# Transformer layer with gated linear attention, spatial gating and gated feed-forward

A Trainium2 kernel in raw Bass, and a series of changes to it. Each change is traced through the code, then its result is given.

The kernel runs one layer on 512 rows of width 1024: normalised projections, an attention branch and a gating branch that are merged, and a feed-forward part most of whose blocks are multiplied in pairs by a seven-product scheme. The weight blocks stream through two `raw` slots, or through two `wp` slots in the pairs; Scalar rounds each block to a high part, GpSimd or Vector subtracts to get the low part, and the Tensor engine sums three products of high and low parts in eight PSUM banks. Vector and Scalar drain those banks and make the next operands in SBUF buffers at fixed offsets, many of which share bytes between phases. No framework orders anything: each engine has its own program, and named semaphores with running counts (`hi_ready`, `product_done`, `joined`, `acc_free` and others) carry the dependencies between engines. At the end Vector adds the last sums to `h`, scales the rows, and the sync engine stores them.

## The inputs

The reference program's inputs, by name, type and shape:

~~~text
x: float32 [1, 512, 1024]
norm1_w: float32 [1, 1024]
w_in: float32 [1, 1024, 7184]
b_in: float32 [1, 7184]
sgu_ln_w: float32 [1, 1024]
sgu_ln_b: float32 [1, 1024]
sgu_w: float32 [1, 8, 128, 128]
sgu_b: float32 [1, 8, 128]
w_gk2: float32 [1, 16, 512]
b_gk: float32 [1, 512]
gla_norm_w: float32 [1, 256]
w_branch_a: float32 [1, 1024, 1024]
w_branch_b: float32 [1, 1024, 1024]
w_out: float32 [1, 1024, 1024]
norm2_w: float32 [1, 1024]
w_ffn_gate: float32 [1, 1024, 2816]
w_ffn_up: float32 [1, 1024, 2816]
w_ffn_down: float32 [1, 2816, 1024]
final_norm_w: float32 [1024]
~~~

## The kernel

This version passes the check below. Parts that the changes do not touch are left out, as marked.

~~~python
from contextlib import ExitStack
import numpy as np
import concourse.bass as bass
from concourse import mybir
ALU = mybir.AluOpType
ACT = mybir.ActivationFunctionType
F32 = mybir.dt.float32
F32R = mybir.dt.float32r
BF16 = mybir.dt.bfloat16
U8 = mybir.dt.uint8
P = 128
SEQ = 512
D = 1024
TT = SEQ // P
KD = D // P
HEADS = 4
DK = 128
DV = 256
CHUNK = 64
NCH = SEQ // CHUNK
GROUPS = 8
LOWRANK = 16
DFF = 2816
KF = DFF // P
EPS = 1e-6
GATE_NORM = 16.0
KV_BANKS = (2, 3, 5)
BLK = 2048
HALF = 512
C_U, C_V, C_Q, C_K, C_VG, C_R, C_LR, C_GA, C_GB = 0, 1024, 2048, 2560, 3072, 4096, 5120, 5136, 6160
B_VG = 0
B_QK = 8
B_RU = 12
B_MERGE = 20
B_OUT = 36
B_FFN = 40
FFN_IT = DFF // 256
PAIRS = FFN_IT - 1
HT = SEQ // 2
DOWN_BLKS = KF // 2
B_DOWN = B_FFN + 2
N_BLKS = B_DOWN + DOWN_BLKS
SKIPPED = 2 * PAIRS
K_QK, K_LR, K_R, K_U, K_GA, K_GB, K_BGK, K_GN, K_N1, K_N2, K_END = 0, 8, 9, 17, 25, 33, 41, 45, 47, 55, 63
WARM_UP = 17
KB = 1024
BASE = 16512
def build(nc, x, x_t, wstream, w_lr, cols, vbias, lnw, lnb, sgub, sgu_wt, w_gk2, ident_d, causal_d, finalw, out):
    with ExitStack() as ctx:
        def sb(name, kb, shape, dtype=F32):
            return nc.alloc_sbuf_tensor_at(name, shape, dtype, offset=BASE + int(kb * KB))
        def sem(name):
            return ctx.enter_context(nc.semaphore(name))
        def at(p, k, o=0):
            i, c = p
            return c * k + o if i is None else i * (2 * k) + (c * k + o)
        raw = [sb(f"raw{s}", 8 * s, [P, BLK]) for s in range(2)]
# ... lines 58 to 88 left out
        yb_lo = sb("yb_lo", 160, [P, KD, SEQ], F32R)
        hx = sb("hx", 140, [P, KD, SEQ])
        tf = [sb(f"tf{n}", 124 + 4 * n, [P, 4, HT]) for n in range(4)]
        tb_hi = [sb(f"tb_hi{n}", 156 + 8 * n, [P, 4, HT], F32R) for n in range(3)]
        tb_lo = [sb(f"tb_lo{n}", 160 + 8 * n, [P, 4, HT], F32R) for n in range(3)]
        wp = [sb(f"wp{c}", 16 * c, [P, 2, KD, 2 * P]) for c in range(2)]
        SLOT = {"A11": 181, "S1": 189, "A22": 189, "S2": 197, "S4": 197, "S3": 32, "A12": 40}
        op_hi = {n: sb(f"{n}_hi", kb, [P, 2, 4, P], F32R) for n, kb in SLOT.items()}
        op_lo = {n: sb(f"{n}_lo", kb + 4, [P, 2, 4, P], F32R) for n, kb in SLOT.items()}
        sq_junk0 = sb("sq_junk0", 190, [P, D])
        sq_junk = sb("sq_junk", 160, [P, D])
        sq_junk2 = sb("sq_junk2", 176, [P, D])
        g = sb("g", 160, [P, HEADS, SEQ])
        cum = sb("cum", 168, [P, NCH, CHUNK])
        rest = sb("rest", 170, [P, NCH, CHUNK])
        expb = sb("expb", 172, [P, NCH, CHUNK])
        ah = [sb(f"ah{s}", 156 + 4 * s, [P, 2, SEQ], F32R) for s in range(2)]
        al = [sb(f"al{s}", 164 + 4 * s, [P, 2, SEQ], F32R) for s in range(2)]
        ken = sb("ken", 176, [P, TT, P])
        osq = sb("osq", 176, [P, SEQ])
        sct = sb("sct", 178, [P, TT, P])
        vst = sb("vst", 180, [P, TT, DV])
        vns = sb("vns", 184, [P, TT, DV])
        state = sb("state", 188, [P, TT - 1, DV])
        kx = sb("kx", 191, [P, TT, CHUNK])
# ... lines 114 to 143 left out
        acc = ctx.enter_context(nc.psum_tensor("acc", [P, 8, HALF], F32))
# ... lines 145 to 183 left out
            sem("branch_done"), sem("branch_free"), sem("prod_ready"), sem("msum_ready"), sem("mg_hi_ready"))
        gate_done, up_done, sil_ready, act_ready = sem("gate_done"), sem("up_done"), sem("sil_ready"), sem("act_ready")
        ah_ready, al_ready = sem("ah_ready"), sem("al_ready")
        k1_landed = [sem(f"k1_landed{c}") for c in range(2)]
        k2_landed = [sem(f"k2_landed{c}") for c in range(2)]
        a21_copied = sem("a21_copied")
        s_formed, op_high, s_low, plain_low = sem("s_formed"), sem("op_high"), sem("s_low"), sem("plain_low")
        t_formed, t_high, t_low = sem("t_formed"), sem("t_high"), sem("t_low")
        product_done, taken, joined = sem("product_done"), sem("taken"), sem("joined")
        silp_ready, pair_ready = sem("silp_ready"), sem("pair_ready")
        first_ms_ready = sem("first_ms_ready")
        h0_low = sem("h0_low")
        y_ready, y_stored = sem("y_ready"), sem("y_stored")
        block = ctx.enter_context(nc.Block())
        def wk(t, s):
            return t[s][:, :].rearrange("p (k n) -> p k n", k=KD)
        def wn(t, s):
            return t[s][:, :].rearrange("p (k n) -> p k n", k=2)
        @block.sync
        def _(sp):
            sp.dma_start(xw[:, 0:2, :], x_t[:, 0:2, :]).then_inc(xt_landed[0], 16)
            sp.dma_start(raw[0][:, 0:D], wstream[0][:, 0:D]).then_inc(first_half_landed, 16)
            sp.dma_start(raw[0][:, D:BLK], wstream[0][:, D:BLK]).then_inc(raw_landed[0], 16)
            sp.dma_start(xw[:, 2:4, :], x_t[:, 2:4, :]).then_inc(xt_landed[1], 16)
            sp.dma_start(raw[1][:, :], wstream[1]).then_inc(raw_landed[1], 16)
            for q in range(2, 4):
                sp.dma_start(xw[:, 2 * q:2 * q + 2, :], x_t[:, 2 * q:2 * q + 2, :]).then_inc(xt_landed[q], 16)
            sp.dma_start(swt[:, :, :], sgu_wt).then_inc(swt_landed, 16)
            for t in range(2):
                sp.dma_start(xn_in[:, t, :], x[t * P:(t + 1) * P, :]).then_inc(x_landed[t], 16)
            sp.wait_ge(block0_low, 1)
            with sp.Fori(1, B_DOWN // 2) as i:
                for s in range(2):
                    sp.wait_ge(hi_ready, i * 2 + (s - 1))
                    sp.wait_ge(lo_ready, i * 2 + (s - 1))
                    sp.dma_start(raw[s][:, :], wstream[bass.ds(i * 2 + s, 1)].rearrange("a p n -> (a p) n")
                                 ).then_inc(raw_landed[s], 16)
            def pair_weights(src, c):
                for hf, landed in enumerate((k1_landed[c], k2_landed[c])):
                    ks = slice(4 * hf, 4 * hf + 4)
                    sp.dma_start(wp[c][:, :, ks, :], src.rearrange("a p (k n) -> p a k n", k=KD)[:, :, ks, :]
                                 ).then_inc(landed, 16)
            def pair_read(p):
                sp.wait_ge(op_high, at(p, 7))
                sp.wait_ge(plain_low, at(p, 3))
                sp.wait_ge(s_formed, at(p, 4))
            sp.wait_ge(hi_ready, B_DOWN)
            sp.wait_ge(lo_ready, B_DOWN)
            pair_weights(wstream[B_DOWN:B_DOWN + 2], 0)
            sp.wait_ge(up_done, 2)
            pair_weights(wstream[B_DOWN + 2:B_DOWN + 4], 1)
            with sp.Fori(1, PAIRS // 2) as i:
                for c in range(2):
                    pair_read((i, c - 1))
                    pair_weights(wstream[bass.ds(i * 4 + (B_DOWN + 2 * c), 2)], c)
            pair_read((None, PAIRS - 1))
            for s in range(2):
                sp.dma_start(raw[s][:, :], wstream[B_DOWN + SKIPPED + s]).then_inc(raw_landed[s], 16)
            with sp.Fori(B_DOWN // 2 + 1, N_BLKS // 2) as i:
                for s in range(2):
                    sp.wait_ge(hi_ready, i * 2 + (s - 1))
                    sp.wait_ge(lo_ready, i * 2 + (s - 1))
                    sp.dma_start(raw[s][:, :], wstream[bass.ds(i * 2 + (SKIPPED + s), 1)].rearrange("a p n -> (a p) n")
                                 ).then_inc(raw_landed[s], 16)
            sp.wait_ge(hi_ready, N_BLKS - 2)
            sp.wait_ge(lo_ready, N_BLKS - 2)
            sp.dma_start(raw[0][:, :], wstream[N_BLKS + SKIPPED - 1]).then_inc(raw_landed[0], 16)
            for t in range(TT - 1):
                sp.wait_ge(y_ready, 2 * t + 2)
                sp.dma_start(out[t * P:(t + 1) * P, :], h[:, t, :]).then_inc(y_stored, 16)
            for hf in range(2):
                sp.wait_ge(y_ready, 2 * TT - 1 + hf)
                hs = slice(hf * HALF, (hf + 1) * HALF)
                sp.dma_start(out[(TT - 1) * P:TT * P, hs], h[:, TT - 1, hs]).then_inc(y_stored, 16)
            sp.wait_ge(y_stored, 16 * (TT + 1))
        @block.gpsimd
        def _(pool):
            def low(b, s, landed):
                pool.wait_ge(raw_landed[s], landed)
                pool.wait_ge(hi_ready, b + 1)
                pool.tensor_tensor(w_lo[s][:, :], raw[s][:, :], w_hi[s][:, :], ALU.subtract).then_inc(lo_ready, 1)
            pool.wait_ge(raw_landed[0], 16)
            pool.wait_ge(hi_ready, 1)
            pool.tensor_tensor(w_lo[0][:, D:BLK], raw[0][:, D:BLK], w_hi[0][:, D:BLK], ALU.subtract).then_inc(lo_ready, 1)
            low(1, 1, 16)
            pool.wait_ge(swt_landed, 16)
            pool.affine_select(out=swt[:, :, :], in_=swt[:, :, :], compare_op=ALU.is_ge, fill=0.0, base=0,
                               pattern=[[0, GROUPS], [1, P]], channel_multiplier=-1).then_inc(swt_masked, 1)
            with pool.Fori(1, B_FFN // 2) as i:
                for s in range(2):
                    low(i * 2 + s, s, i * 16 + 16)
            low(B_FFN, 0, 8 * B_FFN + 16)
            for hf in range(2):
                pool.wait_ge(xt_hi_ready, 4 + hf + 1)
                pool.tensor_tensor(xt_lo[:, 4 * hf:4 * hf + 4, 0:P], hx[:, 4 * hf:4 * hf + 4, 0:P],
                                   xt_hi[:, 4 * hf:4 * hf + 4, 0:P], ALU.subtract).then_inc(h0_low, 1)
            low(B_FFN + 1, 1, 8 * B_FFN + 16)
            def plain(name, c, ks, cs, high):
                pool.wait_ge(op_high, high)
                pool.tensor_tensor(op_lo[name][:, :, :, :], wp[c][:, :, ks, cs], op_hi[name][:, :, :, :], ALU.subtract
                                   ).then_inc(plain_low, 1)
            def a11_low(c, high):
                plain("A11", c, slice(0, 4), slice(0, P), high)
            def a12_low(c, high):
                plain("A12", c, slice(4, 8), slice(0, P), high)
            def a22_low(c, high):
                plain("A22", c, slice(4, 8), slice(P, 2 * P), high)
            def gated_pair(p):
                pool.wait_ge(silp_ready, at(p, 1))
                pool.tensor_tensor(act[:, bass.ds(at(p, 2), 2), :].rearrange("p a (h t) -> p (a h) t", h=2),
                                   silp[:, :, :], cq[:, :, 1, :], ALU.mult).then_inc(pair_ready, 1)
            def pair(p, c, first=False, last=False):
                a12_low(c, at(p, 7, (5 if first else 4) - 7))
                if not first:
                    gated_pair((p[0], p[1] - 1))
                a22_low(c, at(p, 7, 6 - 7))
                if not last:
                    a11_low(1 - c, at(p, 7, 1))
            a11_low(0, 1)
            pair((None, 1), 0, first=True)
            with pool.Fori(1, PAIRS // 2) as i:
                for c in (1, 0):
                    pair((i, 1 - c), c)
            pair((None, PAIRS), 1, last=True)
            pool.wait_ge(product_done, 7 * PAIRS - 3)
            low(B_DOWN, 0, 8 * B_DOWN + 16)
            gated_pair((None, PAIRS))
            low(B_DOWN + 1, 1, 8 * B_DOWN + 16)
            with pool.Fori(B_DOWN // 2 + 1, N_BLKS // 2) as i:
                for s in range(2):
                    low(i * 2 + s, s, i * 16 + 16)
            low(N_BLKS - 1, 0, 16 * (N_BLKS // 2 + 1))
        @block.scalar
        def _(a):
            a.dma_start(par[:, :], cols).then_inc(par_landed, 16)
            a.dma_start(ident[:, :], ident_d).then_inc(ident_landed, 16)
            def high(b, s, landed):
                a.wait_ge(raw_landed[s], landed)
                a.activation(w_hi[s][:, :], raw[s][:, :], ACT.Copy).then_inc(hi_ready, 1)
            def high2(b, s, used, n):
                a.wait_ge(used, n)
                high(b, s, (b - s) * 8 + 16)
            def stats(src, t, junk, n0):
                a.activation(junk[:, :], src, ACT.Square, accum_out=ms[:, t:t + 1]).then_inc(sq_sum, 1)
                a.wait_ge(sq_sum, n0 + t + 1)
                a.activation(sd[:, t:t + 1], ms[:, t:t + 1], ACT.Sqrt, bias=eps, scale=1.0 / D).then_inc(sd_ready, 1)
            def split_turned(t):
                for hf in range(2):
                    a.wait_ge(turned_w, 2 * t + hf + 1)
                    ks, ts = slice(4 * hf, 4 * hf + 4), slice(t * P, (t + 1) * P)
                    a.activation(xt_hi[:, ks, ts], hx[:, ks, ts], ACT.Copy).then_inc(xt_hi_ready, 1)
            def x_high(q):
                a.wait_ge(weighed, 2 * q + 2)
                a.activation(xw_hi[:, 2 * q:2 * q + 2, :], xw[:, 2 * q:2 * q + 2, :], ACT.Copy).then_inc(xw_hi_ready, 1)
            x_high(0)
            a.wait_ge(first_half_landed, 16)
            a.activation(w_hi[0][:, 0:D], raw[0][:, 0:D], ACT.Copy).then_inc(first_half_hi, 1)
            a.wait_ge(raw_landed[0], 16)
            a.activation(w_hi[0][:, D:BLK], raw[0][:, D:BLK], ACT.Copy).then_inc(hi_ready, 1)
            x_high(1)
            high(1, 1, 16)
# ... lines 345 to 364 left out
            a.wait_ge(row_done, 1)
            a.activation(rms_row[:, :], bank[0][:, :], ACT.Copy).then_inc(row_ready, 1)
            for q in range(4):
                a.wait_ge(xw_scaled, 2 * q + 2)
                a.activation(xt_hi[:, 2 * q:2 * q + 2, :], xw[:, 2 * q:2 * q + 2, :], ACT.Copy).then_inc(xt_hi_ready, 1)
            a.wait_ge(lr_landed, 16)
            a.activation(lr_w[:, :, :], lr_raw[:, :, :], ACT.Copy).then_inc(lr_hi_ready, 1)
            a.wait_ge(gk2_landed, 16)
            a.activation(gk2[:, :], gk2_raw[:, :], ACT.Copy).then_inc(gk2_hi_ready, 1)
            for j in range(3):
                high2(6 + j, j % 2, block_used, 3 + j + 1)
            high2(9, 1, acc_done, 16)
            for t in range(TT):
                a.wait_ge(acc_free, 8 + 8 + 2 * t + 2)
                a.activation(vgs[:, 1, t, :], vgs[:, 1, t, :], ACT.Gelu_apprx_tanh).then_inc(vgelu_ready, 1)
            a.wait_ge(lr_done, 1)
            a.activation(glr[:, :], bank[4][:, :], ACT.Identity, bias=par[:, K_LR:K_LR + 1]).then_inc(glr_hi_ready, 1)
            def queries_or_keys(i):
                for j in range(2):
# ... lines 384 to 402 left out
                def silu_r(t):
                    a.wait_ge(tile_done, i * 4 + (8 + t + 1))
                    a.activation(yb[:, bass.ds(i * 2 + t, 1), :], bank[t][:, :].unsqueeze(1), ACT.Silu,
                                 bias=par[:, bass.ds(i * 2 + (K_R + t), 1)]).then_inc(tile_free, 1)
# ... lines 407 to 457 left out
            def stats_h(t):
                a.wait_ge(acc_free, 24 + 2 * t + 2)
                stats(h[:, t, :], t, sq_junk, TT)
            def normalise_h(t):
                a.wait_ge(rstd_ready, TT + t + 1)
                if t >= 2:
                    a.wait_ge(turned, 2 * (t - 1))
                a.activation(hn[:, t % 2, :], h[:, t, :], ACT.Identity, scale=rstd[:, t:t + 1]).then_inc(norm_ready, 1)
# ... lines 466 to 478 left out
            def t_split(n, dst):
                a.wait_ge(t_formed, n + 1)
                a.activation(dst, tf[n][:, :, :], ACT.Copy).then_inc(t_high, 1)
            def a21_copy(c, landed):
                a.wait_ge(k1_landed[c], landed)
                a.activation(diff, wp[c][:, :, 0:4, P:2 * P], ACT.Copy).then_inc(a21_copied, 1)
            def plain_high(name, c, ks, cs, landed, n):
                a.wait_ge(landed[c], n)
                a.activation(op_hi[name][:, :, :, :], wp[c][:, :, ks, cs], ACT.Copy).then_inc(op_high, 1)
            def a11_high(c, n):
                plain_high("A11", c, slice(0, 4), slice(0, P), k1_landed, n)
            def a12_high(c, n):
                plain_high("A12", c, slice(4, 8), slice(0, P), k2_landed, n)
            def a22_high(c, n):
                plain_high("A22", c, slice(4, 8), slice(P, 2 * P), k2_landed, n)
            def s_high(name, src, formed):
                a.wait_ge(s_formed, formed)
                a.activation(op_hi[name][:, :, :, :], src, ACT.Copy).then_inc(op_high, 1)
            def gate(t):
                a.wait_ge(gate_done, t + 1)
                a.activation(sil[:, t, :], bank[t][:, :], ACT.Silu).then_inc(sil_ready, 1)
# ... lines 500 to 512 left out
            def pair_silu(p):
                a.wait_ge(joined, at(p, 5))
                a.wait_ge(taken, at(p, 2))
                a.activation(silp[:, :, :], cq[:, :, 0, :], ACT.Silu).then_inc(silp_ready, 1)
            def take_p1(p, first=False):
                a.wait_ge(product_done, at(p, 7, 1 - 7))
                if not first:
                    a.wait_ge(joined, at(p, 5, 1 - 10))
                a.activation(p1[:, :], bank[0][:, :], ACT.Copy).then_inc(taken, 1)
            def take_c11(p, first=False):
                a.wait_ge(product_done, at(p, 7, 5 - 7))
                if not first:
                    a.wait_ge(pair_ready, at(p, 1, -1))
                a.activation(cq[:, 0, :, :], bank[0][:, :].rearrange("p (g t) -> p g t", g=2), ACT.Copy).then_inc(taken, 1)
            def act_high(m, s):
                a.activation(ah[s][:, :, :], act[:, bass.ds(m * 2, 2), :], ACT.Copy).then_inc(ah_ready, 1)
            def pair(p, c, n, nn, first=False, last=False):
                if not first:
                    a.wait_ge(product_done, at(p, 7, -7))
# ... lines 532 to 563 left out
            a.wait_ge(pair_ready, PAIRS)
            a.dma_start(fw[:, :], finalw.partition_broadcast(P)).then_inc(fw_landed, 16)
            high2(B_DOWN + 2, 0, block_used, 9 + 1)
            act_high(2, 0)
# ... lines 568 to 572 left out
            for t in range(TT):
                a.wait_ge(acc_free, 32 + 2 * t + 1)
                a.activation(sq_junk2[:, 0:HALF], h[:, t, 0:HALF], ACT.Square, accum_out=ms[:, t:t + 1]).then_inc(sq_sum, 1)
                a.wait_ge(sq_sum, 2 * TT + 2 * t + 1)
                a.activation(first_ms[:, t:t + 1], ms[:, t:t + 1], ACT.Identity, bias=eps, scale=1.0 / D
                             ).then_inc(first_ms_ready, 1)
                a.wait_ge(acc_free, 32 + 2 * t + 2)
                a.activation(sq_junk2[:, HALF:D], h[:, t, HALF:D], ACT.Square, accum_out=second_sum[:, t:t + 1]).then_inc(sq_sum, 1)
                a.wait_ge(sq_sum, 2 * TT + 2 * t + 2)
                a.wait_ge(first_ms_ready, t + 1)
                a.activation(sd[:, t:t + 1], second_sum[:, t:t + 1], ACT.Sqrt, bias=first_ms[:, t:t + 1], scale=1.0 / D
                             ).then_inc(sd_ready, 1)
        @block.vector
        def _(v):
            v.memset(eps, EPS).then_inc(eps_set, 1)
            v.memset(keep[:, :], 1.0).then_inc(keep_set, 1)
            v.memset(ones_dv[:, :], 1.0 / DV).then_inc(ones_set, 1)
            v.wait_ge(keep_set, 1)
            v.memset(keep[:, :].rearrange("p (c t) -> p c t", t=CHUNK)[:, :, 0:1], 0.0).then_inc(keep_set, 1)
            v.wait_ge(par_landed, 16)
            def weigh_turned(t):
                for hf in range(2):
                    n = 2 * t + hf
                    v.wait_ge(turned, n + 1)
                    ks = slice(4 * hf, 4 * hf + 4)
# ... lines 598 to 600 left out
            def low_turned(t):
                for hf in range(2):
                    v.wait_ge(xt_hi_ready, 4 + 2 * t + hf + 1)
                    ks, ts = slice(4 * hf, 4 * hf + 4), slice(t * P, (t + 1) * P)
                    v.tensor_tensor(xt_lo[:, ks, ts], hx[:, ks, ts], xt_hi[:, ks, ts], ALU.subtract).then_inc(xt_ready, 1)
            for q in range(4):
                v.wait_ge(xt_landed[q], 16)
# ... lines 608 to 611 left out
                ks = slice(2 * q, 2 * q + 2)
                v.tensor_tensor(xw_lo[:, ks, :], xw[:, ks, :], xw_hi[:, ks, :], ALU.subtract).then_inc(xw_ready, 1)
                if q == 0:
                    v.wait_ge(first_half_hi, 1)
                    v.tensor_tensor(w_lo[0][:, 0:D], raw[0][:, 0:D], w_hi[0][:, 0:D], ALU.subtract).then_inc(block0_low, 1)
            v.wait_ge(ident_landed, 16)
            for t in range(TT):
                v.wait_ge(sd_ready, t + 1)
                v.reciprocal(rstd[:, t:t + 1], sd[:, t:t + 1]).then_inc(rstd_ready, 1)
                v.wait_ge(rstd_ready, t + 1)
                v.tensor_scalar(rms_diag[:, t, :], ident[:, :], rstd[:, t:t + 1], float(DV), ALU.mult, ALU.mult
                                ).then_inc(diag_ready, 1)
            v.wait_ge(vbias_landed, 16)
            def values(i):
                for t in range(TT):
                    for hf in range(2):
                        v.wait_ge(acc_done, i * 8 + (2 * t + hf + 1))
                        cs = slice(hf * HALF, (hf + 1) * HALF)
                        v.scalar_tensor_tensor(vgs[:, i, t, cs], bank[2 * t + hf][:, :], rstd[:, t:t + 1],
                                               vbias_bc[:, i, cs], ALU.mult, ALU.add).then_inc(acc_free, 1)
            values(0)
            v.wait_ge(row_ready, 1)
            for k in range(KD):
                v.tensor_tensor(xw[:, k, :], xw[:, k, :], rms_row[:, :], ALU.mult).then_inc(xw_scaled, 1)
            for q in range(4):
                ks = slice(2 * q, 2 * q + 2)
                v.wait_ge(xt_hi_ready, q + 1)
                v.tensor_tensor(xt_lo[:, ks, :], xw[:, ks, :], xt_hi[:, ks, :], ALU.subtract).then_inc(xt_ready, 1)
            v.wait_ge(lr_hi_ready, 1)
            c3, c2 = slice(96, 96 + LOWRANK), slice(64, 64 + LOWRANK)
            v.tensor_tensor(lr_w[:, :, c3], lr_raw[:, :, c3], lr_w[:, :, c3], ALU.subtract).then_inc(lr_w_ready, 1)
            v.wait_ge(gk2_hi_ready, 1)
            v.tensor_tensor(gk2[c2, :], gk2_raw[c2, :], gk2[c2, :], ALU.subtract).then_inc(gk2_ready, 1)
            v.wait_ge(causal_landed, 16)
            v.memset(causal_f[0:CHUNK, CHUNK:P], 1.0).then_inc(causal_joined, 1)
            v.wait_ge(causal_joined, 1)
# ... lines 648 to 654 left out
            v.scalar_tensor_tensor(glr[c1, :], bank[4][c1, :], par[c1, K_LR:K_LR + 1], glr[c1, :],
                                   ALU.add, ALU.subtract).then_inc(glr_ready, 1)
            for t in range(TT):
                v.wait_ge(vgelu_ready, t + 1)
                for hf in range(2):
                    v.bn_stats(bnst[:, t, hf, :], vgs[:, 1, t, hf * HALF:(hf + 1) * HALF]).then_inc(bn_ready, 1)
                v.wait_ge(bn_ready, 2 * t + 2)
                v.bn_aggr(bnag[:, t, :], bnst[:, t, :, :]).then_inc(bnag_ready, 1)
            for hd in range(HEADS):
                v.wait_ge(zabs_ready, hd + 1)
                v.tensor_scalar(g[:, hd, :], bank[4 + hd][:, :], par[:, K_BGK + hd:K_BGK + hd + 1], 0.0,
                                ALU.add, ALU.min).then_inc(zmin_ready, 1)
            v.wait_ge(zln_ready, 1)
            v.wait_ge(zmin_ready, HEADS)
            v.tensor_tensor(g[:, :, :], g[:, :, :], zabs[:, :, :], ALU.subtract).then_inc(g_ready, 1)
            v.wait_ge(vsd_ready, 1)
            v.reciprocal(rstd[:, :], sd[:, :]).then_inc(vrstd_ready, 1)
            v.wait_ge(vrstd_ready, 1)
            v.wait_ge(ln_landed, 32)
            for t in range(TT):
                v.tensor_scalar(vgs[:, 1, t, :], vgs[:, 1, t, :], bnag[:, t, 0:1], rstd[:, t:t + 1],
                                ALU.subtract, ALU.mult).then_inc(vnorm_ready, 1)
            for t in range(TT):
                v.wait_ge(vnorm_ready, t + 1)
                v.tensor_tensor(vgs[:, 1, t, :], vgs[:, 1, t, :], lnw_bc[:, :], ALU.mult).then_inc(vscaled, 1)
            for t in range(TT):
                v.wait_ge(vscaled, t + 1)
                v.tensor_tensor(vgs[:, 1, t, :], vgs[:, 1, t, :], lnb_bc[:, :], ALU.add).then_inc(vn_ready, 2)
            v.wait_ge(g_ready, 1)
            v.wait_ge(keep_set, 2)
# ... lines 685 to 687 left out
            with v.Fori(0, HEADS) as i:
                v.tensor_tensor_scan(cum[:, :, :].rearrange("p c t -> p (c t)"), keep[:, :],
                                     g[:, bass.ds(i, 1), :].rearrange("p a t -> p (a t)"), 0.0,
                                     ALU.mult, ALU.add).then_inc(cum_ready, 1)
                v.wait_ge(cum_ready, i + 1)
                v.tensor_tensor(rest[:, :, :], cum[:, :, CHUNK - 1:CHUNK].broadcast_to([P, NCH, CHUNK]), cum[:, :, :],
# ... lines 694 to 698 left out
                ends = decay.rearrange("p (t c) -> p t c", c=2)
                v.tensor_tensor(pair_decay[:, :].unsqueeze(2), ends[:, :, 0:1], ends[:, :, 1:2], ALU.mult).then_inc(decayed, 1)
                v.scalar_tensor_tensor(expb[:, :, :].rearrange("p c t -> p (c t)"),
                                       qk[:, bass.ds(i, 1), :].rearrange("p a t -> p (a t)"), DK ** -0.5,
# ... lines 703 to 777 left out
            def residual(t, n0):
                for hf in range(2):
                    v.wait_ge(acc_done, n0 + 2 * t + hf + 1)
                    hs = h[:, t, hf * HALF:(hf + 1) * HALF]
                    v.tensor_tensor(hs, bank[2 * t + hf][:, :], hs, ALU.add).then_inc(acc_free, 1)
            v.wait_ge(h_landed, 16)
            def rstd_h(t):
                v.wait_ge(sd_ready, TT + t + 1)
                v.reciprocal(rstd[:, t:t + 1], sd[:, t:t + 1]).then_inc(rstd_ready, 1)
# ... lines 787 to 803 left out
            def t_low_of(n, dst, high):
                v.wait_ge(t_high, n + 1)
                v.tensor_tensor(dst, tf[n][:, :, :], high, ALU.subtract).then_inc(t_low, 1)
            def form_s1(c, landed, copied):
                v.wait_ge(a21_copied, copied)
                v.wait_ge(k2_landed[c], landed)
                v.tensor_tensor(chain, diff, wp[c][:, :, 4:8, P:2 * P], ALU.add).then_inc(s_formed, 1)
            def form_s3(c):
                v.tensor_tensor(diff, wp[c][:, :, 0:4, 0:P], diff, ALU.subtract).then_inc(s_formed, 1)
            def form_s2(c):
                v.tensor_tensor(chain, chain, wp[c][:, :, 0:4, 0:P], ALU.subtract).then_inc(s_formed, 1)
            def form_s4(c):
                v.tensor_tensor(chain, wp[c][:, :, 4:8, 0:P], chain, ALU.subtract).then_inc(s_formed, 1)
            def s_low_of(name, src, high):
                v.wait_ge(op_high, high)
                v.tensor_tensor(op_lo[name][:, :, :, :], src, op_hi[name][:, :, :, :], ALU.subtract).then_inc(s_low, 1)
# ... lines 820 to 828 left out
            def first_gated(t):
                v.wait_ge(sil_ready, t + 1)
                v.wait_ge(up_done, t + 1)
                v.tensor_tensor(act[:, t, :], bank[2 + t][:, :], sil[:, t, :], ALU.mult).then_inc(act_ready, 1)
            v.tensor_tensor(tf[2][:, :, :], b22, b12, ALU.subtract).then_inc(t_formed, 1)
            t_low_of(1, tb_lo[1][:, :, :], tb_hi[1][:, :, :])
# ... lines 835 to 845 left out
            def join_u2(p):
                v.wait_ge(product_done, at(p, 7, 3 - 7))
                v.wait_ge(taken, at(p, 2, -1))
                v.tensor_tensor(u2[:, :], bank[1][:, :], p1[:, :], ALU.add).then_inc(joined, 1)
            def join_u3(p):
                v.wait_ge(product_done, at(p, 7, 4 - 7))
                v.wait_ge(joined, at(p, 5, 1 - 5))
                v.tensor_tensor(u3[:, :], bank[3][:, :], u2[:, :], ALU.add).then_inc(joined, 1)
            def quarter(n, b, u):
                return v.tensor_tensor(cq[:, n, :, :], bank[b][:, :].rearrange("p (g t) -> p g t", g=2),
                                       u[:, :].rearrange("p (g t) -> p g t", g=2), ALU.add)
            def join_c22(p, first=False):
                if not first:
                    v.wait_ge(pair_ready, at(p, 1, -1))
                v.wait_ge(joined, at(p, 5, 2 - 5))
                quarter(3, 2, u3).then_inc(joined, 1)
            def join_c21(p):
                v.wait_ge(product_done, at(p, 7, 6 - 7))
                quarter(2, 3, u2).then_inc(joined, 1)
            def join_c12(p):
                v.wait_ge(product_done, at(p, 7))
                quarter(1, 2, u2).then_inc(joined, 1)
            def act_low(m, s):
                v.wait_ge(ah_ready, m + 1)
                v.tensor_tensor(al[s][:, :, :], act[:, bass.ds(m * 2, 2), :], ah[s][:, :, :], ALU.subtract
                                ).then_inc(al_ready, 1)
            def pair(p, c, nn, first=False, last=False):
                if not first:
                    form_s2(c)
                    join_c12((p[0], p[1] - 1))
                    s_low_of("S2", chain, at(p, 7, 5 - 7))
                    v.wait_ge(s_low, at(p, 4, 3 - 4))
                    form_s4(c)
                join_u2(p)
                s_low_of("S4", chain, at(p, 7))
                if not last:
                    v.wait_ge(s_low, at(p, 4))
                    form_s1(1 - c, nn, at(p, 1, 1))
                if last:
                    act_low(0, 0)
                join_u3(p)
                join_c22(p, first)
                if last:
                    act_low(1, 1)
                if not last:
                    form_s3(1 - c)
                join_c21(p)
# ... lines 893 to 895 left out
                    v.wait_ge(s_low, at(p, 4, 1))
            pair((None, 1), 0, 16, first=True)
            with v.Fori(1, PAIRS // 2) as i:
                pair((i, 0), 1, i * 16 + 16)
                pair((i, 1), 0, i * 16 + 16)
            pair((None, PAIRS), 1, 0, last=True)
            join_c12((None, PAIRS))
            act_low(2, 0)
            with v.Fori(0, 4) as i:
                for s in range(2):
                    act_low(i * 2 + (3 + s), 1 - s)
            v.wait_ge(fw_landed, 16)
            def finish(t):
                v.wait_ge(sd_ready, 2 * TT + t + 1)
                v.reciprocal(rstd[:, t:t + 1], sd[:, t:t + 1]).then_inc(rstd_ready, 1)
                v.wait_ge(rstd_ready, 2 * TT + t + 1)
                for hf in range(2):
                    hs = slice(hf * HALF, (hf + 1) * HALF)
                    v.scalar_tensor_tensor(h[:, t, hs], h[:, t, hs], rstd[:, t:t + 1], fw[:, hs], ALU.mult, ALU.mult
                                           ).then_inc(y_ready, 1)
            residual(0, 24)
            finish(0)
            residual(1, 24)
            residual(2, 24)
            finish(1)
            residual(3, 24)
            finish(2)
            finish(3)
        @block.tensor
        def _(pe):
            def turn(src, dst0, t):
                pe.wait_ge(norm_ready, t + 1)
                for hf in range(2):
                    for k in range(4):
                        c = (4 * hf + k) * P
                        last = pe.transpose(bank[dst0 + hf][:, k * P:(k + 1) * P], src[:, c:c + P], ident[:, :])
                    last.then_inc(turned, 1)
            def arrived(b):
                pe.wait_ge(hi_ready, b + 1)
                pe.wait_ge(lo_ready, b + 1)
            def tile_T(dst, wh, wl, t, rh, rl, ts=slice(0, SEQ)):
                cs = slice(t * P, (t + 1) * P)
                for k in range(KD):
                    pe.matmul(dst, wh[:, k, cs], rh[:, k, ts], start=(k == 0), stop=False)
                    pe.matmul(dst, wh[:, k, cs], rl[:, k, ts], start=False, stop=False)
                    last = pe.matmul(dst, wl[:, k, cs], rh[:, k, ts], start=False, stop=(k == KD - 1))
                return last
            def block_N(s, lh, ll, first, last, before=None, between=None, order=range(TT)):
                wh, wl = wn(w_hi, s), wn(w_lo, s)
                for t in order:
                    if before is not None:
                        before(t)
                    for hf in range(2):
                        cs = slice(hf * HALF, (hf + 1) * HALF)
                        for k in range(2):
                            ts = slice(t * P, (t + 1) * P)
                            dst = bank[2 * t + hf][:, :]
                            pe.matmul(dst, lh[:, k, ts], wh[:, k, cs], start=(first and k == 0), stop=False)
                            pe.matmul(dst, lh[:, k, ts], wl[:, k, cs], start=False, stop=False)
                            mm = pe.matmul(dst, ll[:, k, ts], wh[:, k, cs], start=False, stop=(last and k == 1))
                        if last:
                            mm.then_inc(acc_done, 1)
                        if between is not None and hf == 0:
                            between(t)
                if not last:
                    mm.then_inc(block_used, 1)
# ... lines 962 to 981 left out
            for b in range(1, B_QK):
# ... lines 983 to 986 left out
                if b == 4:
                    pe.wait_ge(diag_ready, TT)
                    pe.wait_ge(acc_free, 8 + 1)
                    for t in range(TT):
                        mm = pe.matmul(bank[0][:, t * P:(t + 1) * P], ones_dv[:, :], rms_diag[:, t, :], start=True, stop=True)
                    mm.then_inc(row_done, 1)
                def free(t):
                    if b == 4:
                        pe.wait_ge(acc_free, 8 + 2 * t + 2)
                        if t == 0:
                            pe.wait_ge(row_ready, 1)
# ... lines 998 to 1027 left out
                def gate_tile(j, t):
                    n = 2 * j + t
                    pe.wait_ge(tile_free, i * 4 + (8 + n + 3))
                    tile_T(bank[t][:, :], wk(w_hi, j), wk(w_lo, j), t, xt_hi, xt_lo).then_inc(tile_done, 1)
                def mix(q):
                    w = swt[:, bass.ds(i * 2 + q, 1), :].rearrange("p a t -> p (a t)")
                    for n in range(TT):
                        mm = pe.matmul(bank[4 - q][:, n * P:(n + 1) * P], vns[:, n, q * P:(q + 1) * P], w,
                                       start=True, stop=True)
                    mm.then_inc(mixed_done, 1)
# ... lines 1038 to 1081 left out
            with pe.Fori(0, KD // 2) as i:
                for j in range(2):
                    arrived(i * 4 + (B_MERGE + j))
                    for t in range(2):
# ... lines 1086 to 1089 left out
                        if n == 3:
                            pe.wait_ge(ya_ready, KD)
                        tile_T(bank[n][:, :], wk(w_hi, j), wk(w_lo, j), t, xt_hi, xt_lo).then_inc(tile_done, 1)
                pe.wait_ge(branch_free, i * 2 + 1)
                for j, (yh, yl) in enumerate(((ya_hi, ya_lo), (yb_hi, yb_lo))):
                    arrived(i * 4 + (B_MERGE + 2 + j))
                    for t in range(2):
                        tile_T(bank[4 + 2 * j + t][:, :], wk(w_hi, j), wk(w_lo, j), t, yh, yl).then_inc(branch_done, 1)
            pe.wait_ge(tile_free, 4 + 40)
            for j in range(4):
                arrived(B_OUT + j)
                pe.wait_ge(branch_free, 2 * j + 3)
                ks = slice(2 * j, 2 * j + 2)
                def products_read(t):
                    if j == 0 and t >= 2:
                        pe.wait_ge(prod_ready, 2 * KD - 2 + 2 * (t - 2))
                def turn_h(t):
                    if j == 3 and t >= 2:
                        turn(hn[:, t - 2, :], 2 * (t - 2), t - 2)
                block_N(j % 2, mg_hi[:, ks, :], mg_lo[:, ks, :], j == 0, j == 3, products_read, turn_h)
            s0, s1 = slice(0, SEQ // 2), slice(SEQ // 2, SEQ)
            arrived(B_FFN)
            pe.wait_ge(h0_low, 2)
            pe.wait_ge(xt_ready, 4 + 2)
            for t in range(2):
                tile_T(bank[t][:, s0], wk(w_hi, 0), wk(w_lo, 0), t, xt_hi, xt_lo, s0)
            turn(hn[:, 0, :], 4, 2)
            arrived(B_FFN + 1)
            for t in range(2):
                tile_T(bank[2 + t][:, s0], wk(w_hi, 1), wk(w_lo, 1), t, xt_hi, xt_lo, s0)
                if t == 0:
                    turn(hn[:, 1, :], 6, 3)
            pe.wait_ge(xt_ready, 4 + 6)
            for t in range(2):
                tile_T(bank[t][:, s1], wk(w_hi, 0), wk(w_lo, 0), t, xt_hi, xt_lo, s1).then_inc(gate_done, 1)
            for t in range(2):
                tile_T(bank[2 + t][:, s1], wk(w_hi, 1), wk(w_lo, 1), t, xt_hi, xt_lo, s1).then_inc(up_done, 1)
            x11 = (xt_hi[:, 0:4, 0:HT], xt_lo[:, 0:4, 0:HT])
            x21 = (xt_hi[:, 4:8, 0:HT], xt_lo[:, 4:8, 0:HT])
# ... lines 1129 to 1131 left out
            def product(name, x, b, start):
# ... lines 1133 to 1141 left out
                mm.then_inc(product_done, 1)
            def pair(p, first=False):
                pe.wait_ge(op_high, p * 7 + (1 - 7))
                pe.wait_ge(plain_low, p * 3 + (1 - 3))
# ... lines 1146 to 1156 left out
                product("S1", t1, 2, True)
                pe.wait_ge(s_low, p * 4 + ((2 if first else 3) - 4))
                if first:
                    pe.wait_ge(t_low, 2)
# ... lines 1161 to 1179 left out
            with pe.Fori(2, PAIRS + 1) as p:
                pair(p)
            def down(m, s, first=False, last=False):
                arrived(m + B_DOWN)
                pe.wait_ge(al_ready, m + 1)
                def free(t):
                    if first and t == 0:
                        pe.wait_ge(taken, 2 * PAIRS)
                    if first and t == 1:
                        pe.wait_ge(joined, 5 * PAIRS)
                block_N(s, ah[s], al[s], first, last, free)
# ... lines 1191 to 1196 left out
def _t_block(w, c0):
    return w[:, c0:c0 + 256].reshape(KD, P, 256).transpose(1, 0, 2).reshape(P, BLK)
def _n_block(w, j, c0=0):
    return w[256 * j:256 * (j + 1), c0:c0 + D].reshape(2, P, D).transpose(1, 0, 2).reshape(P, BLK)
def _tiles(v):
    return v.reshape(-1, P).T
# ... lines 1203 to 1211 left out
def kernel(x, norm1_w, w_in, b_in, sgu_ln_w, sgu_ln_b, sgu_w, sgu_b, w_gk2, b_gk, gla_norm_w,
# ... lines 1213 to 1253 left out
    aps = {k: nc.dram_tensor(k, a.shape, mybir.dt.from_np(a.dtype), kind="ExternalInput").ap() for k, a in arrays.items()}
    aps["out"] = nc.dram_tensor("out", (SEQ, D), F32, kind="ExternalOutput").ap()
# ... lines 1256 to 1259 left out
~~~

## The check

Each version is built for the chip and then run in the instruction-level simulator with its race detector on. The run must end, and the outputs must be finite and agree with the reference within bounds. A version can fail by a data race (a PSUM bank conflict among them), a semaphore race, a deadlock, NaN or inf, wrong values, a read of memory that it has not written, or a refusal by the build. The simulator fills memory that was never written with NaN and refuses most reads of bytes that still belong to an earlier tile.

## Change 1, to the kernel above

~~~diff
--- before.py
+++ after.py
@@ -1109,10 +1109,18 @@
                 block_N(j % 2, mg_hi[:, ks, :], mg_lo[:, ks, :], j == 0, j == 3, products_read, turn_h)
             s0, s1 = slice(0, SEQ // 2), slice(SEQ // 2, SEQ)
             arrived(B_FFN)
+            pe.wait_ge(xt_hi_ready, 4 + 4)
+            wh, wl = wk(w_hi, 0), wk(w_lo, 0)
+            for t in range(2):
+                for k in range(KD):
+                    for w in (wh, wl):
+                        pe.matmul(bank[t][:, s0], w[:, k, t * P:(t + 1) * P], xt_hi[:, k, s0],
+                                  start=(k == 0 and w is wh), stop=False)
             pe.wait_ge(h0_low, 2)
             pe.wait_ge(xt_ready, 4 + 2)
             for t in range(2):
-                tile_T(bank[t][:, s0], wk(w_hi, 0), wk(w_lo, 0), t, xt_hi, xt_lo, s0)
+                for k in range(KD):
+                    pe.matmul(bank[t][:, s0], wh[:, k, t * P:(t + 1) * P], xt_lo[:, k, s0], start=False, stop=(k == KD - 1))
             turn(hn[:, 0, :], 4, 2)
             arrived(B_FFN + 1)
             for t in range(2):
~~~

The change splits the first-half gate tiles of the first FFN block, so that both weight parts multiply xt_hi for both tiles before xt_lo is waited for and multiplied. Two things are to be checked: whether xt_hi_ready at 8 guarantees that xt_hi[:, :, s0] is complete and bank[0] and bank[1] are drained, and whether each bank's open sum survives until its xt_lo matmuls.

Four splits of `xw` raise `xt_hi_ready` to 4, and `split_turned(t)` adds one for each half of a row tile, in the numbering that `low_turned` reads as `4 + 2 * t + hf + 1`. Tiles 0 and 1 bring it to 8, and `s0` is columns 0 to 255, exactly those tiles. Banks 0 and 1 last took the transposes of row tile 0. Vector's `weigh_turned` waits for them with `v.wait_ge(turned, n + 1)`, and Scalar takes `hx` only behind `turned_w`. The count 8 therefore lies after that chain. The four `turned` increments that it needs are issued earlier, inside `block_N` at `j == 3`, so the new wait closes no circle.

Each bank gets 16 matmuls on `xt_hi` and then 8 on `xt_lo`, the 24 products of `tile_T`. Only the first has `start=True`. Per the Trainium skill's PSUM page, later matmuls add where the bit is set, and only a Tensor engine instruction, such as another `first_mm` in that bank, clears it. Between the parts the Tensor engine writes only banks 0 and 1, one opening each. The `turn` into banks 4 and 5 and the `s1` openings come afterwards, and `gate` reads after `gate_done`, so both sums stay whole.

Verdict: it passes the check.

Result: the version passed the check.

## Change 2, to the kernel above

~~~diff
--- before.py
+++ after.py
@@ -632,7 +632,8 @@
             values(0)
             v.wait_ge(row_ready, 1)
             for k in range(KD):
-                v.tensor_tensor(xw[:, k, :], xw[:, k, :], rms_row[:, :], ALU.mult).then_inc(xw_scaled, 1)
+                v.scalar_tensor_tensor(xw[:, k, :], xw[:, k, :], par[:, K_N1 + k:K_N1 + k + 1], rms_row[:, :],
+                                       ALU.mult, ALU.mult).then_inc(xw_scaled, 1)
             for q in range(4):
                 ks = slice(2 * q, 2 * q + 2)
                 v.wait_ge(xt_hi_ready, q + 1)
@@ -877,6 +878,8 @@
                     v.wait_ge(s_low, at(p, 4, 3 - 4))
                     form_s4(c)
                 join_u2(p)
+                if first:
+                    join_u3(p)
                 s_low_of("S4", chain, at(p, 7))
                 if not last:
                     v.wait_ge(s_low, at(p, 4))
~~~

The change multiplies xw by the K_N1 columns of par as well as by rms_row, and adds a call of join_u3 before s_low_of("S4") in the first pair. Two things are to be checked: whether xw carries the K_N1 weight exactly once when xt_hi and xt_lo are made, and whether joined rises by exactly five per pair, as waits through at(p, 5) assume.

Scalar's `x_high(q)` reads `xw` only after `a.wait_ge(weighed, 2 * q + 2)`, one count for each k slice, and `xt_hi` and `xt_lo` are later split from that same `xw`. The slices already count as weighed before `rms_row` is applied, so the new `par` factor weights them a second time. That concerns values, which are compared only once the run has ended; the pairs come earlier.

`join_u3` reads `bank[3]` behind `product_done` 4 and `joined` 1, and then raises `joined`. In the first pair the added call follows `join_u2`, so `joined` reaches 2 there, Vector's signal that `bank[3]` has been read. `join_c21` reads `bank[3]` behind `product_done` 6, so the sixth product goes into that bank.

Vector continues with `s_low_of("S4", ...)` and `form_s1`, then calls `join_u3` again. Its waits, 4 and 1, are already met and set no bound against the sixth product, while the signal 2 is already out. A Vector read of `bank[3]` and matmul writes to it are unordered and may coincide, which the Trainium skill's PSUM page calls a collision. The pair also raises `joined` six times instead of five.

Verdict: it fails with a data race.

Result: the version failed with a data race.

~~~text
PsumBankConflict: PSUM bank conflict (core 0): DVE READ(acc) and the earlier PE WRITE(acc) both use PSUM bank 3, partitions 0-31, and nothing orders them: the earlier instruction is PE instruction #2488 and engine DVE is only synchronized with PE instructions through #2449. Two engines may not access one 2048-byte PSUM bank within the same 32-partition quadrant at the same time, reads included and whether or not their bytes overlap (here partitions 0-127 on PE and 0-127 on DVE): the bank is one single-ported RAM per partition and the hardware does not arbitrate. On trn2 the NEFF runs to completion and NRT reports TRAINIUM_NC_ERROR_TYPE_PSUM_COLLISION (NRT_EXEC_COMPLETED_WITH_ERR, code 1004), a colliding read can return corrupted data and a colliding Activation or DVE write is mostly dropped; measured for every pairing of a PE write, an Activation read or write and a DVE read or write in one block, clean across quadrants and across banks. Order the two with a semaphore wait, or put them on different banks. (neuron-cc's scheduler fences such pairs, in a pass concourse does not run; Tile serializes the accesses to each PSUM bank.)
[cut]
~~~

## Change 3, to the kernel above

This one passes the check and is taken as given; later changes start from it.

~~~diff
--- before.py
+++ after.py
@@ -98,6 +98,7 @@
         sq_junk0 = sb("sq_junk0", 190, [P, D])
         sq_junk = sb("sq_junk", 160, [P, D])
         sq_junk2 = sb("sq_junk2", 176, [P, D])
+        weighed_h = sb("weighed_h", 181, [P, 3, HALF])
         g = sb("g", 160, [P, HEADS, SEQ])
         cum = sb("cum", 168, [P, NCH, CHUNK])
         rest = sb("rest", 170, [P, NCH, CHUNK])
@@ -193,7 +194,9 @@
         silp_ready, pair_ready = sem("silp_ready"), sem("pair_ready")
         first_ms_ready = sem("first_ms_ready")
         h0_low = sem("h0_low")
-        y_ready, y_stored = sem("y_ready"), sem("y_stored")
+        vector_scaled, pool_scaled, scalar_scaled, y_stored = (
+            sem("vector_scaled"), sem("pool_scaled"), sem("scalar_scaled"), sem("y_stored"))
+        right_weighed, last_weighed = sem("right_weighed"), sem("last_weighed")
         block = ctx.enter_context(nc.Block())
         def wk(t, s):
             return t[s][:, :].rearrange("p (k n) -> p k n", k=KD)
@@ -249,10 +252,14 @@
             sp.wait_ge(lo_ready, N_BLKS - 2)
             sp.dma_start(raw[0][:, :], wstream[N_BLKS + SKIPPED - 1]).then_inc(raw_landed[0], 16)
             for t in range(TT - 1):
-                sp.wait_ge(y_ready, 2 * t + 2)
+                sp.wait_ge(vector_scaled, t + 1 if t < 2 else 4)
+                sp.wait_ge(pool_scaled, min(t + 1, 2))
                 sp.dma_start(out[t * P:(t + 1) * P, :], h[:, t, :]).then_inc(y_stored, 16)
             for hf in range(2):
-                sp.wait_ge(y_ready, 2 * TT - 1 + hf)
+                if hf == 0:
+                    sp.wait_ge(scalar_scaled, 1)
+                else:
+                    sp.wait_ge(vector_scaled, 5)
                 hs = slice(hf * HALF, (hf + 1) * HALF)
                 sp.dma_start(out[(TT - 1) * P:TT * P, hs], h[:, TT - 1, hs]).then_inc(y_stored, 16)
             sp.wait_ge(y_stored, 16 * (TT + 1))
@@ -313,6 +320,15 @@
                 for s in range(2):
                     low(i * 2 + s, s, i * 16 + 16)
             low(N_BLKS - 1, 0, 16 * (N_BLKS // 2 + 1))
+            pool.wait_ge(fw_landed, 16)
+            for t in range(2):
+                pool.wait_ge(acc_free, 32 + 2 * t + 2)
+                pool.tensor_tensor(weighed_h[:, t, :], h[:, t, HALF:D], fw[:, HALF:D], ALU.mult).then_inc(right_weighed, 1)
+                pool.wait_ge(rstd_ready, 2 * TT + t + 1)
+                pool.wait_ge(right_weighed, t + 1)
+                pool.tensor_scalar(h[:, t, HALF:D], weighed_h[:, t, :], rstd[:, t:t + 1], None, ALU.mult).then_inc(pool_scaled, 1)
+            pool.wait_ge(acc_free, 32 + 7)
+            pool.tensor_tensor(weighed_h[:, 2, :], h[:, 3, 0:HALF], fw[:, 0:HALF], ALU.mult).then_inc(last_weighed, 1)
         @block.scalar
         def _(a):
             a.dma_start(par[:, :], cols).then_inc(par_landed, 16)
@@ -582,6 +598,9 @@
                 a.wait_ge(first_ms_ready, t + 1)
                 a.activation(sd[:, t:t + 1], second_sum[:, t:t + 1], ACT.Sqrt, bias=first_ms[:, t:t + 1], scale=1.0 / D
                              ).then_inc(sd_ready, 1)
+            a.wait_ge(last_weighed, 1)
+            a.wait_ge(rstd_ready, 3 * TT)
+            a.activation(h[:, 3, 0:HALF], weighed_h[:, 2, :], ACT.Copy, scale=rstd[:, 3:4]).then_inc(scalar_scaled, 1)
         @block.vector
         def _(v):
             v.memset(eps, EPS).then_inc(eps_set, 1)
@@ -905,22 +924,32 @@
                 for s in range(2):
                     act_low(i * 2 + (3 + s), 1 - s)
             v.wait_ge(fw_landed, 16)
-            def finish(t):
+            def add_half(t, hf):
+                v.wait_ge(acc_done, 24 + 2 * t + hf + 1)
+                hs = h[:, t, hf * HALF:(hf + 1) * HALF]
+                v.tensor_tensor(hs, bank[2 * t + hf][:, :], hs, ALU.add).then_inc(acc_free, 1)
+            def root(t):
                 v.wait_ge(sd_ready, 2 * TT + t + 1)
                 v.reciprocal(rstd[:, t:t + 1], sd[:, t:t + 1]).then_inc(rstd_ready, 1)
+            def scale_half(t, hf):
                 v.wait_ge(rstd_ready, 2 * TT + t + 1)
-                for hf in range(2):
-                    hs = slice(hf * HALF, (hf + 1) * HALF)
-                    v.scalar_tensor_tensor(h[:, t, hs], h[:, t, hs], rstd[:, t:t + 1], fw[:, hs], ALU.mult, ALU.mult
-                                           ).then_inc(y_ready, 1)
-            residual(0, 24)
-            finish(0)
-            residual(1, 24)
-            residual(2, 24)
-            finish(1)
-            residual(3, 24)
-            finish(2)
-            finish(3)
+                hs = slice(hf * HALF, (hf + 1) * HALF)
+                v.scalar_tensor_tensor(h[:, t, hs], h[:, t, hs], rstd[:, t:t + 1], fw[:, hs], ALU.mult, ALU.mult
+                                       ).then_inc(vector_scaled, 1)
+            add_half(0, 0)
+            add_half(0, 1)
+            for t in range(2):
+                add_half(t + 1, 0)
+                root(t)
+                scale_half(t, 0)
+                add_half(t + 1, 1)
+            add_half(3, 0)
+            root(2)
+            add_half(3, 1)
+            scale_half(2, 0)
+            scale_half(2, 1)
+            root(3)
+            scale_half(3, 1)
         @block.tensor
         def _(pe):
             def turn(src, dst0, t):
~~~

## Change 4, on top of change 3

~~~diff
--- before.py
+++ after.py
@@ -194,8 +194,7 @@
         silp_ready, pair_ready = sem("silp_ready"), sem("pair_ready")
         first_ms_ready = sem("first_ms_ready")
         h0_low = sem("h0_low")
-        vector_scaled, pool_scaled, scalar_scaled, y_stored = (
-            sem("vector_scaled"), sem("pool_scaled"), sem("scalar_scaled"), sem("y_stored"))
+        left_ready, right_ready, y_stored = sem("left_ready"), sem("right_ready"), sem("y_stored")
         right_weighed, last_weighed = sem("right_weighed"), sem("last_weighed")
         block = ctx.enter_context(nc.Block())
         def wk(t, s):
@@ -252,14 +251,11 @@
             sp.wait_ge(lo_ready, N_BLKS - 2)
             sp.dma_start(raw[0][:, :], wstream[N_BLKS + SKIPPED - 1]).then_inc(raw_landed[0], 16)
             for t in range(TT - 1):
-                sp.wait_ge(vector_scaled, t + 1 if t < 2 else 4)
-                sp.wait_ge(pool_scaled, min(t + 1, 2))
+                sp.wait_ge(left_ready, t + 1)
+                sp.wait_ge(right_ready, t + 1)
                 sp.dma_start(out[t * P:(t + 1) * P, :], h[:, t, :]).then_inc(y_stored, 16)
-            for hf in range(2):
-                if hf == 0:
-                    sp.wait_ge(scalar_scaled, 1)
-                else:
-                    sp.wait_ge(vector_scaled, 5)
+            for hf, ready in enumerate((left_ready, right_ready)):
+                sp.wait_ge(ready, TT)
                 hs = slice(hf * HALF, (hf + 1) * HALF)
                 sp.dma_start(out[(TT - 1) * P:TT * P, hs], h[:, TT - 1, hs]).then_inc(y_stored, 16)
             sp.wait_ge(y_stored, 16 * (TT + 1))
@@ -326,7 +322,7 @@
                 pool.tensor_tensor(weighed_h[:, t, :], h[:, t, HALF:D], fw[:, HALF:D], ALU.mult).then_inc(right_weighed, 1)
                 pool.wait_ge(rstd_ready, 2 * TT + t + 1)
                 pool.wait_ge(right_weighed, t + 1)
-                pool.tensor_scalar(h[:, t, HALF:D], weighed_h[:, t, :], rstd[:, t:t + 1], None, ALU.mult).then_inc(pool_scaled, 1)
+                pool.tensor_scalar(h[:, t, HALF:D], weighed_h[:, t, :], rstd[:, t:t + 1], None, ALU.mult).then_inc(right_ready, 1)
             pool.wait_ge(acc_free, 32 + 7)
             pool.tensor_tensor(weighed_h[:, 2, :], h[:, 3, 0:HALF], fw[:, 0:HALF], ALU.mult).then_inc(last_weighed, 1)
         @block.scalar
@@ -600,7 +596,7 @@
                              ).then_inc(sd_ready, 1)
             a.wait_ge(last_weighed, 1)
             a.wait_ge(rstd_ready, 3 * TT)
-            a.activation(h[:, 3, 0:HALF], weighed_h[:, 2, :], ACT.Copy, scale=rstd[:, 3:4]).then_inc(scalar_scaled, 1)
+            a.activation(h[:, 3, 0:HALF], weighed_h[:, 2, :], ACT.Copy, scale=rstd[:, 3:4]).then_inc(left_ready, 1)
         @block.vector
         def _(v):
             v.memset(eps, EPS).then_inc(eps_set, 1)
@@ -931,25 +927,25 @@
             def root(t):
                 v.wait_ge(sd_ready, 2 * TT + t + 1)
                 v.reciprocal(rstd[:, t:t + 1], sd[:, t:t + 1]).then_inc(rstd_ready, 1)
-            def scale_half(t, hf):
+            def scale_half(t, hf, ready):
                 v.wait_ge(rstd_ready, 2 * TT + t + 1)
                 hs = slice(hf * HALF, (hf + 1) * HALF)
                 v.scalar_tensor_tensor(h[:, t, hs], h[:, t, hs], rstd[:, t:t + 1], fw[:, hs], ALU.mult, ALU.mult
-                                       ).then_inc(vector_scaled, 1)
+                                       ).then_inc(ready, 1)
             add_half(0, 0)
             add_half(0, 1)
             for t in range(2):
                 add_half(t + 1, 0)
                 root(t)
-                scale_half(t, 0)
+                scale_half(t, 0, left_ready)
                 add_half(t + 1, 1)
             add_half(3, 0)
             root(2)
             add_half(3, 1)
-            scale_half(2, 0)
-            scale_half(2, 1)
+            scale_half(2, 0, left_ready)
+            scale_half(2, 1, right_ready)
             root(3)
-            scale_half(3, 1)
+            scale_half(3, 1, right_ready)
         @block.tensor
         def _(pe):
             def turn(src, dst0, t):
~~~

The change replaces the three per-engine completion semaphores of the final scaling with left_ready and right_ready, one for each half of a row tile. Two things are to be checked: whether left_ready at t + 1 proves h[:, t, 0:HALF] final with vector and scalar both raising it, and whether right_ready at t + 1 proves h[:, t, HALF:D] final with gpsimd and vector both raising it.

`left_ready` is raised by Vector in `scale_half(0, 0)`, `scale_half(1, 0)` and `scale_half(2, 0)`, then by Scalar for tile 3. Scalar first waits for `rstd_ready` at `3 * TT`, which is 12 and comes from `root(3)`. On Vector `root(3)` stands behind all three left halves, and the Trainium skill's PSUM page states that VectorE's queue is strict FIFO. Counts 1 to 4 therefore name tiles 0 to 3.

`right_ready` is raised by GpSimd for tiles 0 and 1 and by Vector in `scale_half(2, 1, right_ready)` and `scale_half(3, 1, right_ready)`. In this stage Vector waits for `fw_landed`, `acc_done`, `sd_ready` and `rstd_ready`. Scalar's `sd_ready` in turn follows `acc_free`, `sq_sum` and `first_ms_ready`. None of these follows a GpSimd scaling, and Vector waits for no store.

Vector's increment for tile 2 can therefore land while the sync engine still waits for `right_ready` 1 for tile 0. That wait may be met by GpSimd's tile 0 or by Vector's tile 2. In the second case the store can read `h[:, 0, HALF:D]` before GpSimd has scaled it, a hazard on a chip as well.

Verdict: it fails with a semaphore race.

Result: the version failed with a semaphore race.

~~~text
SemaphoreRace: DVE (I-1893) increments semaphore 230:right_ready from 2 to 3 and is not ordered after SP (I-294)'s wait for it >= 1, which can be met by Pool (I-460) (incremented it to 1) and also by this update: on hardware the wait may pass after either.
~~~
